# A change to a kernel

A Trainium2 kernel in Tile. Each change is traced through the code before it is run; then its result is given, and at the end why.

## The inputs

From the reference program:

~~~python
D_MODEL = 1024
BATCH = 1
SEQ = 512
DEPTH = 2
N_GROUPS = 4
HEADS = 4
HEAD_DIM = 64
D_GROUP = HEADS * HEAD_DIM
D_MIX = N_GROUPS * D_GROUP
D_FF = 2816
Q_BLOCK = 128
ROPE_THETA = 10000.0
MLA_Q_RANK = 256
MLA_KV_RANK = 128
MLA_D_NOPE = 64
MLA_D_ROPE = 32
MLA_D_V = 64
NSA_CMP_LEN = 32
NSA_CMP_STRIDE = 16
NSA_SEL_LEN = 64
NSA_N_SEL = 8
NSA_N_INIT = 1
NSA_N_LOCAL = 2
NSA_WINDOW = 512
DSA_TOPK = 256
DSA_IDX_HEADS = 8
DSA_IDX_DIM = 32
DN_ALPHA = (2.0 * DEPTH) ** 0.25
DN_BETA = (8.0 * DEPTH) ** -0.25
LN_EPS = 1e-5
RMS_EPS = 1e-6
NEG_INF = -1e30
FORCE_SCORE = 1e4
D_IN = sum(w for _, w in IN_SPLITS)
DEPTH_2 = 1
SSM_EXPAND = 2
SSM_D_INNER = SSM_EXPAND * D_MODEL
SSM_HEAD_DIM = 64
SSM_HEADS = SSM_D_INNER // SSM_HEAD_DIM
SSM_GROUPS = 4
SSM_HEADS_PER_GROUP = SSM_HEADS // SSM_GROUPS
SSM_D_STATE = 128
SSM_CONV = 4
SSM_CHUNK = 128
SSM_BC_DIM = SSM_GROUPS * SSM_D_STATE
SSM_CONV_DIM = SSM_D_INNER + 2 * SSM_BC_DIM
SSM_NORM_GROUP = SSM_D_INNER // SSM_GROUPS
def setup_inputs(seed=0):
    out = dict(first_inputs(seed))
    for name, value in second_inputs(seed + 1).items():
        if name != "x":
            out[name + "_2"] = value
    return out
def setup_inputs(seed=0):
    import zlib
    import numpy as np
    out = dict(_drawn_inputs(seed))
    spreads = {}
    factors = {'mla_q_norm': 6.572,
     'mla_kv_norm': 4.177,
     'group_norm_g': 2.876,
     'ssm_conv_b_2': 4.273,
     'lru_b_r_2': 29.215,
     'lru_b_i_2': 8.0,
     'ssm_norm_w_2': 2.695,
     'lru_conv_b_2': 3.137}
    for name, (base, spread) in spreads.items():
        noise = np.random.default_rng([zlib.crc32(name.encode()), seed]).standard_normal(out[name].shape)
        drawn = base * np.exp(spread * noise) if base else spread * noise
        out[name] = jnp.asarray(drawn.astype(out[name].dtype))
    for name, factor in factors.items():
        out[name] = (out[name] * factor).astype(out[name].dtype)
    return out
~~~

## The kernel

This version passes the check below. Parts that the changes do not touch are left out, as marked.

~~~python
from collections import deque
from contextlib import ExitStack
import numpy as np
import concourse.bass as bass
import concourse.tile as tile
from concourse import mybir
F32 = mybir.dt.float32
F32R = mybir.dt.float32r
BF = mybir.dt.bfloat16
I32 = mybir.dt.int32
AF = mybir.ActivationFunctionType
OP = mybir.AluOpType
AX = mybir.AxisListType
P = 128
S = 512
NT = 4
KD = 8
# ... lines 18 to 24 stand in the diff
_VECS = {}
_NV = [0]
def _vec(name, n):
    _VECS[name] = _NV[0]
    _NV[0] += n
for _l in range(2):
    for _n in ("ln1_g", "ln1_b", "ln2_g", "ln2_b", "ln3_g", "ln3_b", "group_norm_g"):
# ... lines 32 to 35 left out
for _n, _w in (("norm1_w", 8), ("norm2_w", 8), ("norm_f_w", 8), ("b_gate", 16), ("cw", 96), ("cb", 24),
# ... lines 37 to 47 left out
TOK_GROUPS = (("dsa", 1324, 1748), ("dsaq", 1068, 1324), ("mla", 0, 416), ("nsaq", 416, 736), ("nsak", 736, 1068),
              ("sbv", 2260, 2516))
def _col_blocks(w):
    k, c = w.shape
    return w.reshape(k // P, P, c // P, P).transpose(2, 1, 0, 3).reshape(c // P, P, k)
# ... lines 53 to 58 stand in the diff
    f = np.float32
    p = np.arange(P)[:, None]
    j = np.arange(P)[None, :]
    t = np.arange(S).astype(f)
    out = {
        "ident": p == j, "tri": p <= j, "ntri": -(p >= j).astype(f),
        "causal": np.where(j > p, f(NEG), f(0)), "strict": np.where(j <= p, f(NEG), f(0)),
        "ssd": np.where(j < p, f(NEG), f(0)),
    }
    tok = np.arange(NT)[None, :, None] * P + np.arange(P)[:, None, None]
    ok = (16 * np.arange(31) + 31)[None, None, :] <= tok
    out["cmpneg"] = np.where(ok, f(0), f(NEG)).reshape(P, 124)
    out["cmpok"] = ok.reshape(P, 124)
    for d in (64, 32):
        inv = f(10000.0) ** (-np.arange(0, d, 2, dtype=f) / f(d))
        ang = t[:, None] * inv[None, :]
        c, s = np.cos(ang).astype(f), np.sin(ang).astype(f)
        for n, a in ((f"c{d}", np.concatenate([c, c], 1)), (f"s{d}", np.concatenate([-s, s], 1))):
            out[n] = a.reshape(NT, P, d).transpose(1, 0, 2).reshape(P, NT * d)
    return np.concatenate([np.asarray(out[n], f) for n in _CST], axis=1)
def _pair_selectors():
    sel = np.zeros((64, 16, 2, 64), np.float32)
# ... lines 81 to 84 left out
    return sel.reshape(64, 16 * P)
def _layouts(a):
    o = {}
    o["x"] = a["x"][0].T.reshape(KD, P, S).transpose(1, 0, 2)
    ffn_in, ffn_out, grp = [], [], {n: [] for n, _, _ in TOK_GROUPS}
    sbqk, uq, ukv, wc1, wc2, wout = [], [], [], [], [], []
    vec = np.zeros((P, NVEC), np.float32)
    def put(name, v):
# ... lines 93 to 99 stand in the diff
            grp[n].append(_row_blocks(w[:, c0:c1]))
        sbqk.append(_col_blocks(w[:, 1748:2260]))
        uq.append(_row_blocks(a["mla_w_uq"][l]))
        ukv.append(a["mla_w_ukv"][l])
        c1 = [a[f"nsa_cmp_{n}1"][l].reshape(32, 64, 64).transpose(1, 0, 2).reshape(64, 2048) for n in ("wk", "wv")]
        wc1.append(np.concatenate(c1, 0))
        k2, v2 = a["nsa_cmp_wk2"][l], a["nsa_cmp_wv2"][l]
        wc2.append(np.concatenate([np.concatenate([k2, k2], 1), np.concatenate([v2, v2], 1)], 0))
        wout.append(_col_blocks(a["w_out"][l]))
        for n in ("ln1_g", "ln1_b", "ln2_g", "ln2_b", "ln3_g", "ln3_b", "group_norm_g", "mla_q_norm", "mla_kv_norm"):
# ... lines 110 to 116 stand in the diff
        o["g_" + n] = np.stack(grp[n])
    o["sbqk"], o["uq"], o["ukv"], o["wc1"], o["wc2"] = map(np.stack, (sbqk, uq, ukv, wc1, wc2))
    o["wout"] = np.stack(wout)
    w = a["w_in_2"][0]
    o["w_gate"] = _col_blocks(w[:, :2048])
    o["w_z"] = _col_blocks(w[:, 2048:4096])
    o["w_xbc"] = _col_blocks(w[:, 4096:7168])
    o["w_dt"] = _row_blocks(w[:, 7168:7200])
    o["w_lx"] = _col_blocks(w[:, 7200:8480])
    o["w_ly"] = _col_blocks(w[:, 8480:9760])
    o["w_ri"] = np.concatenate([a["lru_w_r_2"][0], a["lru_w_i_2"][0]], 2)
    o["w_ossm"] = _col_blocks(a["w_out_ssm_2"][0])
    o["w_olru"] = _col_blocks(a["w_out_lru_2"][0])
    o["w_o2"] = _col_blocks(a["w_out_2"][0])
    for n in ("norm1_w", "norm2_w", "ssm_norm_w"):
        put(n, _cols(a[n + "_2"][0]))
    put("norm_f_w", _cols(a["norm_f_w_2"]))
    put("b_gate", _cols(a["b_branch_gate_2"][0]))
    put("cw", a["ssm_conv_w_2"][0].reshape(4, 24, P).transpose(2, 1, 0).reshape(P, 96))
    put("cb", _cols(a["ssm_conv_b_2"][0]))
    put("ssm_d", _cols(np.repeat(a["ssm_d_2"][0], 64)))
    put("lw", a["lru_conv_w_2"][0].reshape(4, 10, P).transpose(2, 1, 0).reshape(P, 40))
# ... lines 139 to 142 left out
    put("dt_bias", np.broadcast_to(a["ssm_dt_bias_2"][0][None], (P, 32)))
    put("a_log", np.broadcast_to(a["ssm_a_log_2"][0][None], (P, 32)))
# ... lines 145 to 147 left out
    return {n: np.ascontiguousarray(v) for n, v in o.items()}
class Slot:
    def __init__(self, ap, free, i):
        self.ap_, self.free, self.i = ap, free, i
# ... lines 152 to 159 left out
class Engine:
    def __init__(self, engine):
        self.engine = engine
# ... lines 163 to 168 left out
class Core:
    def __init__(self, nc):
        for n in ("tensor", "vector", "scalar", "gpsimd", "sync"):
            setattr(self, n, Engine(getattr(nc, n)))
def interleave(streams):
    done = [0] * len(streams)
    live = set(range(len(streams)))
    def when(j):
        _, units, start, end = streams[j]
# ... lines 178 to 185 left out
class Outcome:
    def __init__(self, net, g, b):
        self.net = net
        nc = net.nc
        g, b = net.v(g, 0, KD), net.v(b, 0, KD)
        self.cols = net.small("fcol")
        self.gains, self.consts = net.small("fgain"), net.small("fcon")
        self.g2, self.gb = self.cols[:, :KD], self.cols[:, KD:2 * KD]
        g1 = self.cols[:, 2 * KD:3 * KD]
        nc.vector.tensor_tensor(g1, g, g, op=OP.mult)
        nc.vector.tensor_reduce(self.gains[:, 0:1], g1, op=OP.add, axis=AX.X)
        nc.vector.tensor_scalar(self.g2, g1, 2.0, None, op0=OP.mult)
        nc.vector.scalar_tensor_tensor(self.gb, g, 2.0, b, op0=OP.mult, op1=OP.mult)
        nc.vector.tensor_reduce(self.gains[:, 1:2], self.gb, op=OP.add, axis=AX.X)
        nc.vector.tensor_tensor(g1, b, b, op=OP.mult)
        nc.vector.tensor_reduce(self.gains[:, 2:3], g1, op=OP.add, axis=AX.X)
        p = net.ps("fcp")
        nc.tensor.matmul(p[:, :3], net.mean, self.gains[:, :3], start=True, stop=True)
        nc.vector.tensor_scalar(self.consts[:, :3], p[:, :3], 0.5, None, op0=OP.mult)
        self.last = self.consts[:, 4:8].rearrange("p (o k) -> p o k", o=2)
        nc.vector.tensor_scalar(self.last, self.cols[:, :2 * KD].rearrange("p (o k) -> p o k", o=2)[:, :, KD - 2:],
                                1.0 / 1024, None, op0=OP.mult)
        self.g = g
        self.totals = [net.running(n) for n in ("fq", "fg", "fb")]
    def take(self, x, k, c):
        net = self.net
# ... lines 212 to 214 left out
        if k >= KD - 2:
            for t in range(c.start, c.stop, P):
                i = t // P
                mm(self.sums[:, i:i + 1], sq[:, t:t + P], net.part, start=False, stop=True, skip_group_check=True)
                mm(self.sums[:, 4 + i:12 + i:4], x[:, t:t + P], self.last[:, :, k - KD + 2], start=False, stop=True, skip_group_check=True)
            return
        net.add_in(self.totals[0], sq, c)
        for total, gain in zip(self.totals[1:], (self.g2, self.gb)):
            t = net.begin(total)
            if total[1]:
                net.nc.vector.scalar_tensor_tensor(t, x, gain[:, k:k + 1], t, op0=OP.mult, op1=OP.add)
            else:
                net.nc.vector.tensor_scalar(t, x, gain[:, k:k + 1], None, op0=OP.mult)
                total[1].add(0)
        if k == KD - 3:
            self.sums = net.ps("fsums")
            for o, total in enumerate(self.totals):
                for t in range(NT):
                    mm(self.sums[:, 4 * o + t:4 * o + t + 1], total[0][:, t * P:(t + 1) * P], net.part, start=o + t == 0,
                       stop=True, skip_group_check=True)
            self.totals.clear()
    def norm(self, mu, r, c):
        net, tt, stt = self.net, self.net.nc.vector.tensor_tensor, self.net.nc.vector.scalar_tensor_tensor
        n = mu.shape[1]
        q, a, b = (self.sums[:, o + c.start // P:o + c.start // P + n] for o in (0, 4, 8))
        st = net.small("fst")
        v, t = st[:, :n], st[:, 4:4 + n]
        stt(v, mu, self.consts[:, 0:1], a, op0=OP.mult, op1=OP.add)
        tt(v, v, mu, op=OP.mult)
        tt(v, v, q, op=OP.add)
        tt(v, v, r, op=OP.mult)
        stt(t, mu, self.consts[:, 1:2], b, op0=OP.mult, op1=OP.add)
        tt(v, v, t, op=OP.add)
        tt(v, v, r, op=OP.mult)
        net.nc.vector.tensor_scalar(v, v, self.consts[:, 2:3], 1e-6, op0=OP.add, op1=OP.add)
        self.st, self.r = st, net.rsqrt(st, 0, 16, 32, n)
    def spread(self):
# ... lines 252 to 257 stand in the diff
        self.lower = self.nc.vector
        self.cp = ctx.enter_context(tc.tile_pool(name="cp", bufs=1))
        self.ar = ctx.enter_context(tc.tile_pool(name="ar", bufs=1))
        self.wp = ctx.enter_context(tc.tile_pool(name="wp", bufs=1))
        self.sp = ctx.enter_context(tc.tile_pool(name="sp", bufs=1))
        self.pp = ctx.enter_context(tc.tile_pool(name="pp", bufs=1, space=bass.MemoryType.PSUM))
        self.dp = ctx.enter_context(tc.tile_pool(name="dp", bufs=1, space=bass.MemoryType.DRAM))
        self.slots = deque(range(NSLOT))
        self.banks = deque(range(4))
        self.gbanks = deque(range(4, 8))
        self.smalls = deque(range(28))
    def a(self, name, dt=F32):
        i = self.slots.popleft()
        return Slot(self.ar.tile([P, S], dt, name=name, tag=f"s{i}", bufs=1), self.slots, i)
    def ps(self, name):
        i = self.banks.popleft()
        return Slot(self.pp.tile([P, S], F32, name=name, tag=f"b{i}", bufs=1), self.banks, i)
    def pg(self, name):
        i = self.gbanks.popleft()
        return Slot(self.pp.tile([P, S], F32, name=name, tag=f"b{i}", bufs=1), self.gbanks, i)
    def join_banks(self):
        assert len(self.gbanks) == 4
        self.banks.extend(self.gbanks)
        self.gbanks = self.banks
    def part_banks(self):
        assert len(self.banks) == 8
        self.gbanks = deque(self.banks.popleft() for _ in range(4))
    def small(self, name):
        i = self.smalls.popleft()
        return Slot(self.sp.tile([P, 48], F32, name=name, tag=f"m{i}", bufs=1), self.smalls, i)
    def use_tables(self, name):
        with self.tc.issue_after(self.last.ins):
            self.nc.scalar.preload_act_table_set(name)
    def setup(self):
# ... lines 292 to 296 left out
        c = {n: self.cst[:, o:o + w] for n, (o, w) in _CST.items()}
# ... lines 298 to 307 left out
    def setup_later(self):
        nc, c = self.nc, self.c
        with self.tc.issue_after(self.low.ins):
            self.bf = self.cp.tile([P, 4, P], BF, name="bfc")
            for i, n in enumerate(("ident", "causal", "strict", "ssd")):
# ... lines 313 to 317 left out
            nc.vector.tensor_scalar(self.hv, self.vec[:, _VECS["cw"]:_VECS["cw"] + 120], 0.5, None, op0=OP.mult)
            self.ey = self.cp.tile([64, 32], F32R, name="ey")
            nc.vector.tensor_tensor(self.ey, self.ident[:64, :32], self.ident[:64, 32:64], op=OP.add)
    def v(self, name, i=0, n=1):
# ... lines 322 to 328 stand in the diff
        nc = self.nc
        raw = self.wload(src, n)
        hi = self.wp.tile([P, WCH], F32R, name="whi", tag="whi", bufs=4)
        lo = self.wp.tile([P, WCH], F32R, name="wlo", tag="wlo", bufs=4)
# ... lines 333 to 343 stand in the diff
        h, l = self.a(name + "h", F32R), self.a(name + "l", F32R)
        nc.scalar.activation(h, ps, AF.Copy, scale=scale)
        nc.vector.scalar_tensor_tensor(l, ps, scale, h.bitcast(F32), op0=OP.mult, op1=OP.subtract)
        return h, l
    def mm3(self, out, l, r, first, last):
        mm = self.nc.tensor.matmul
        mm(out, l[0], r[0], start=first, stop=False)
        mm(out, l[0], r[1], start=False, stop=False)
        mm(out, l[1], r[0], start=False, stop=last)
    def gemm(self, src, xs, name, m=P):
        out = self.pg(name)
        k, n = 0, len(xs)
        per = min(n, WCH // m)
        parts = -(-n // per)
        per = -(-n // parts)
        while k < n:
            c = min(per, n - k)
            w = self.wchunk(src[:, k * m:(k + c) * m], c * m)
            for i in range(c):
                self.mm3(out[:m], [q[:, i * m:(i + 1) * m] for q in w], xs[k + i], k + i == 0, k + i == n - 1)
            k += c
        return out
    def blocks(self, srcs, xs, name, tail):
        n = len(srcs)
        for m in range(n - tail):
            yield m, ALL, self.gemm(srcs[m], xs, name)
        ws = [(self.kept if m < n - 1 else self.wchunks)(srcs[m], len(xs)) for m in range(n - tail, n)]
        for half in HALVES:
            for i, w in list(enumerate(ws))[::1 if half.start == 0 else -1]:
                out = self.pg(name)
                for k, x in enumerate(xs):
                    self.mm3(out[:, half], w[k], [q[:, half] for q in x], k == 0, k == len(xs) - 1)
                yield n - tail + i, half, out
                del out
    def gemm_head(self, srcs, xs, name, ws=None):
        ws = ws or [self.wchunks(s, len(xs)) for s in srcs]
        outs = [self.pg(name) for _ in srcs]
        for half in HALVES:
            for k, x in enumerate(xs):
                for out, w in zip(outs, ws):
                    self.mm3(out[:, half], w[k], [q[:, half] for q in x], k == 0, k == len(xs) - 1)
        return outs
    def wchunks(self, src, n, m=P, lower=None):
        per = -(-n // -(-n // min(n, WCH // m)))
        out = []
        for k in range(0, n, per):
            c = min(per, n - k)
            w = self.wchunk(src[:, k * m:(k + c) * m], c * m, lower or self.nc.gpsimd)
            out += [[q[:, i * m:(i + 1) * m] for q in w] for i in range(c)]
        return out
    def kept(self, src, n):
        out = []
        for k in range(0, n, 8):
            c = min(8, n - k)
            raw = self.wload(src[:, k * P:(k + c) * P], c * P)
            for j in range(0, c, 4):
                w = min(4, c - j) * P
                hi, lo = self.a("kwh", F32R), self.a("kwl", F32R)
                r = raw[:, j * P:j * P + w]
                self.nc.scalar.copy(hi[:, :w], r)
                self.nc.gpsimd.tensor_tensor(lo[:, :w], r, hi[:, :w].bitcast(F32), op=OP.subtract)
                out += [[q[:, i * P:(i + 1) * P] for q in (hi, lo)] for i in range(w // P)]
        return out
    def gemm_tok(self, src, xs, n, name, head=False):
        outs = [self.pg(f"{name}{t}") for t in range(NT)]
        kn = len(xs)
        if head:
            ws = self.wchunks(src, kn, n)
            for ts in ((0, 1), (2, 3)):
                for k in range(kn):
                    for t in ts:
                        self.mm3(outs[t][:, :n], [q[:, t * P:(t + 1) * P] for q in xs[k]], ws[k], k == 0, k == kn - 1)
            return outs
        k = 0
        per = min(kn, WCH // n)
        while k < kn:
            c = min(per, kn - k)
            w = self.wchunk(src[:, k * n:(k + c) * n], c * n)
# ... lines 422 to 427 left out
    def rsqrt(self, st, v, r, t, w):
# ... lines 429 to 431 left out
        for _ in range(3):
# ... lines 433 to 442 left out
    def token_sums(self, out, q, c, scale, start=True):
        for i, t in enumerate(range(c.start, c.stop, P)):
            self.nc.tensor.matmul(out[:, i:i + 1], q[:, t:t + P], scale[:, :1], start=start, stop=True,
                                  skip_group_check=not start)
# ... lines 447 to 450 left out
    def inv_rms(self, q, scale, eps, c=ALL):
# ... lines 452 to 456 left out
        nc.vector.tensor_scalar(st[:, :n], vp[:, :n], scale, eps, op0=OP.mult, op1=OP.add)
        r = self.rsqrt(st, 0, 16, 32, n)
        rp = self.ps("rbc")
        self.spread(rp, r, n)
        return rp
# ... lines 462 to 477 left out
    def running(self, name):
        return [None, set(), name]
    def begin(self, total):
# ... lines 481 to 489 stand in the diff
        shift, halves, left = None, [], {0: KD, 256: KD}
        for m, c, p in blocks:
            for t in range(c.start, c.stop, 256):
                left[t] -= 1
            nc.vector.scalar_tensor_tensor(x[m][:, c], x[m][:, c], scale, p[:, c], op0=OP.mult, op1=OP.add)
            del p
            if m < 4:
                self.add_in(total, x[m], c)
                if m == 3:
# ... lines 499 to 501 left out
                    for k in range(4):
                        nc.vector.tensor_tensor(x[k], x[k], shift, op=OP.subtract)
                        self.square_in(q, x[k], ALL)
                        if then:
                            fused.take(x[k], k, ALL)
                continue
            nc.vector.tensor_tensor(x[m][:, c], x[m][:, c], shift[:, c], op=OP.subtract)
            if not any(left.values()):
# ... lines 510 to 512 left out
            if then:
                fused.take(x[m], m, c)
            if left[c.start]:
                continue
            n = (c.stop - c.start) // P
            sums = fused.sums[:, 16 + 8 * (c.start // 256):] if then else self.ps("sums")
            self.token_sums(sums, rest[0], c, self.part, not then)
            self.token_sums(sums[:, 4:], q[0], c, self.part, not then)
            st = self.small("lnst")
            mu, v = st[:, :n], st[:, 4:4 + n]
            nc.vector.tensor_scalar(mu, sums[:, :n], -1.0, None, op0=OP.mult)
            nc.vector.tensor_tensor(v, mu, sums[:, :n], op=OP.mult)
            nc.vector.scalar_tensor_tensor(v, sums[:, 4:4 + n], eps, v, op0=OP.add, op1=OP.add)
            r = self.rsqrt(st, 4, 16, 32, n)
            if then:
                fused.norm(mu, r, c)
            nc.vector.tensor_tensor(mu, mu, r, op=OP.mult)
            del sums
            rm = self.ps("rbc")
            self.spread(rm, r, n)
            self.spread(rm[:, 256:], mu, n)
# ... lines 534 to 546 stand in the diff
            nc.vector.tensor_tensor(y, y, rm[:, 256:], op=OP.add)
# ... lines 548 to 553 stand in the diff
                    nc.scalar.activation(y, y, AF.Identity, scale=self.v(g, k), bias=self.v(b, k))
# ... lines 555 to 576 stand in the diff
            nc.vector.scalar_tensor_tensor(x[m][:, c], p[:, c], scale, x[m][:, c], op0=OP.mult, op1=OP.add)
            del p
            self.square_in(q, x[m], c)
# ... lines 580 to 587 stand in the diff
            for k in range(KD):
# ... lines 589 to 610 stand in the diff
        c = self.c[f"c{d2}"][:, t * d2:(t + 1) * d2].rearrange("p (o s d) -> p o s d", o=1, s=2)
        s = self.c[f"s{d2}"][:, t * d2:(t + 1) * d2].rearrange("p (o s d) -> p o s d", o=1, s=2)
        tmp = self.a(name)[:, :nh * d2].rearrange("p (h s d) -> p h s d", h=nh, s=2)
        nc.vector.tensor_tensor(tmp, z[:, :, ::-1, :], s.to_broadcast([P, nh, 2, d]), op=OP.mult)
        nc.vector.tensor_tensor(out, z, c.to_broadcast([P, nh, 2, d]), op=OP.mult)
        nc.vector.tensor_tensor(out, out, tmp, op=OP.add)
    def halves(self, ap, nh):
        return ap.rearrange("p (h s d) -> p h s d", h=nh, s=2)
    def transpose4(self, srcs, name, rows=P):
        out = self.ps(name)
        for t, s in enumerate(srcs):
            self.nc.tensor.transpose(out[:rows, t * P:(t + 1) * P], s, self.ident)
        return out
    def evac(self, ps, name, rows=P, scale=1.0, dt=F32, eng="act"):
        o = self.a(name, dt)
        if eng == "act":
            self.nc.scalar.activation(o[:rows], ps[:rows], AF.Copy, scale=scale)
        else:
            self.nc.vector.tensor_scalar(o[:rows], ps[:rows], scale, None, op0=OP.mult)
        return o
    def softmax_units(self, score, vals, scale, finish):
        nc = self.nc
        for qb in range(NT):
# ... lines 634 to 637 left out
            for h0 in range(0, 4, per):
                hs = range(h0, h0 + per)
                sc = self.ps("sc")
                for i, h in enumerate(hs):
                    score(qb, h, sc[:, i * w:(i + 1) * w], w)
                nc.vector.tensor_reduce(st[:, h0:h0 + per], sc[:, :per * w].rearrange("p (h k) -> p h k", h=per),
                                        op=OP.max, axis=AX.X, negate=True)
                if scale != 1.0:
                    nc.vector.tensor_scalar(st[:, h0:h0 + per], st[:, h0:h0 + per], scale, None, op0=OP.mult)
                p = self.a("sp")
                for i, h in enumerate(hs):
                    nc.scalar.activation(p[:, i * w:(i + 1) * w], sc[:, i * w:(i + 1) * w], AF.Exp, scale=scale,
                                         bias=st[:, h:h + 1], accum_out=st[:, 4 + h:5 + h])
                for k in range(per * (qb + 1)):
                    nc.tensor.transpose(sc[:, k * P:(k + 1) * P], p[:, k * P:(k + 1) * P], self.ident)
                ts = self.a("sts")
# ... lines 654 to 690 left out
    def stack_q(self, q):
        nc = self.nc
        st = []
        for t in range(NT):
            o = self.a("qs", F32R)
            o4 = o.rearrange("p (h b d) -> p h b d", h=4, b=2)
            src = q[t].rearrange("p (h d) -> p h d", h=4)
# ... lines 698 to 702 left out
    def stack_k(self, k):
        nc = self.nc
        st = []
        for t in range(NT):
            o = self.a("kst", F32R)
            src = k[t][:, None, :].to_broadcast([P, 2, 64])
            hi = o[:, :P].rearrange("p (b d) -> p b d", b=2)
# ... lines 710 to 714 left out
    def proj(self, src, xs, n, name, head=False):
# ... lines 716 to 724 left out
    def proj_pairs(self, src, xs, name):
        banks = [self.pg(f"{name}{i}") for i in range(2)]
        for k, w in enumerate(self.wchunks(src, len(xs), 256)):
            for t in range(NT):
                out = banks[t // 2][:, (t % 2) * 256:(t % 2 + 1) * 256]
                l = [q[:, t * P:(t + 1) * P] for q in xs[k]]
                for i, (a, b) in enumerate(((0, 0), (0, 1), (1, 0))):
                    self.nc.tensor.matmul(out, l[a], w[b], start=k + i + t % 2 == 0, stop=k == len(xs) - 1 and i == 2,
                                          skip_group_check=True)
        return [self.evac(b, name, eng=("act", "dve")[i]) for i, b in enumerate(banks)]
    def index_scores(self, z):
# ... lines 736 to 739 left out
        for t in range(NT):
# ... lines 741 to 746 left out
            src = ri[:, None, 256:288].to_broadcast([P, 2, 32])
            nc.vector.tensor_copy(kk[:, 0:2], src)
            nc.vector.tensor_tensor(kk[:, 2:4], src, kk[:, 0:2].bitcast(F32), op=OP.subtract)
            if t:
                qt = []
                for i in range(2):
                    qi = self.a("qi", F32R)
                    q4 = qi.rearrange("p (h b i) -> p h b i", h=4, b=4)
                    src = ri[:, i * P:(i + 1) * P].rearrange("p (h i) -> p h i", h=4)
# ... lines 756 to 808 left out
        nc, io = self.nc, self.io
# ... lines 810 to 839 left out
    def compress(self, l, zt):
        nc, io = self.nc, self.io
# ... lines 842 to 871 left out
        hr = self.a("hr")
# ... lines 873 to 881 left out
    def compressed(self, qt, cmp, gt, y4):
# ... lines 883 to 885 left out
        for qb in range(NT):
# ... lines 887 to 907 left out
            ts = self.a("cts")
# ... lines 909 to 956 left out
    def mix(self, l, xs):
        nc, io = self.nc, self.io
        self.use_tables("natural_log_exp_and_others")
        self.lower = nc.gpsimd
# ... lines 961 to 1051 left out
        def nsa():
            qt, kts, vs, cmp = nsa_in
            nsa_in.clear()
# ... lines 1055 to 1062 left out
        self.join_banks()
        interleave([(latent(), 11, 0.0, 0.3), (prepare(), 9, 0.0, 0.3), (nsa(), 26, 0.3, 1.0),
                    (self.stick_breaking(sq, sk, zv, Y), 20, 0.3, 1.0), (dsa(), 11, 0.6, 1.0)])
        self.part_banks()
        ys = []
# ... lines 1068 to 1076 stand in the diff
        t = self.a(name)
        e, d, s, q = (t[:, i * w:(i + 1) * w] for i in range(4)) if w <= 128 else None
        nc.vector.scalar_tensor_tensor(e, v, -1.0, v, op0=OP.mult, op1=OP.min)
        nc.scalar.activation(e, e, AF.Exp)
# ... lines 1081 to 1091 left out
    def conv(self, p, w, b, name):
        nc = self.nc
        y = self.a(name)
        nc.scalar.activation(y, p, AF.Identity, scale=w[:, 3:4], bias=b)
# ... lines 1096 to 1103 left out
    def spill(self, tiles, name):
        d = self.dp.tile([P, len(tiles), S], F32, name=name)
        for i, t in enumerate(tiles):
            self.nc.sync.dma_start(d[:, i], t)
        tiles.clear()
        return d
    def fetch(self, d, i, name):
        t = self.a(name)
        self.nc.scalar.dma_start(t, d[:, i])
        return t
# ... lines 1114 to 1120 left out
    def recurrent(self, xs):
        nc, io = self.nc, self.io
        sp8 = self.rates
        rs, ius, gys = [], [], []
        def gates(j, u, us):
# ... lines 1126 to 1131 left out
            last = nc.scalar.activation(i, pi, AF.Sigmoid, bias=self.v("b_i", j))
# ... lines 1133 to 1136 left out
        first = self.gemm_head([io["w_lx"][0], io["w_ly"][0], io["w_lx"][1]], xs, "plx")
        before = None
        for j in range(10):
# ... lines 1140 to 1152 left out
            last = nc.scalar.activation(q, q, AF.Sigmoid, scale=2.0 * (2.0 / np.pi) ** 0.5)
# ... lines 1154 to 1156 left out
        last = gates(9, *before)
# ... lines 1158 to 1161 left out
        def gate(i, after):
# ... lines 1163 to 1167 left out
        for j in range(10):
# ... lines 1169 to 1177 left out
            if j < KD:
                t, last = gate(j, sigmoids)
                nc.sync.dma_start(ds[:, j], t)
                del t
        ys = []
        with self.tc.issue_after(last.ins), self.tc.issue_after(decay.ins):
            for j in range(10):
                a, t = rs[j]
                last = nc.scalar.activation(t, t, AF.Sqrt)
# ... lines 1187 to 1200 left out
    def ssd(self, xs):
        nc, io = self.nc, self.io
# ... lines 1203 to 1205 left out
        raw = self.evac(self.gemm(io["w_dt"], xs, "pdt", m=32), "dtr", rows=32)
# ... lines 1207 to 1240 left out
        ys = []
        for g in range(4):
# ... lines 1243 to 1292 left out
            for p in range(4):
                yd = self.ps("yd")
                for i in range(2):
                    r = 2 * p + i
                    h = 8 * g + r
                    rp = self.ps("rp")
# ... lines 1299 to 1302 left out
                    for c in range(NT):
                        nc.scalar.activation(lm[:, c * P:(c + 1) * P], rp[:, c * P:(c + 1) * P], AF.Exp,
                                             bias=ncs[:, c * 32 + h:c * 32 + h + 1])
# ... lines 1306 to 1324 left out
                pz = self.gemm(io["w_z"][4 * g + p], xs, "pz")
                t = self.a("tz")
                nc.scalar.activation(t, pz, AF.Tanh, scale=0.5)
# ... lines 1328 to 1332 left out
                yg.append(y)
                del y, s, t, pz
            del cb, ct, xdt, st, sel, selr
            rp = self.inv_rms(q, 1.0 / 512, 4e-6)
            for p in range(4):
                nc.vector.tensor_tensor(yg[p], yg[p], rp, op=OP.mult)
                ys.append(self.split_scaled(yg[p], self.v("ssm_norm_w", 4 * g + p), "ysp"))
            del yg, rp, q
        return ys
    def second(self, x, xs):
        nc, io = self.nc, self.io
        dx = self.spill(x, "dx")
        self.lower = nc.gpsimd
        dl, ds = self.recurrent(xs)
        ys = self.ssd(xs)
        self.lower = nc.vector
        xs.clear()
        o = []
        for m in range(KD):
            p = self.gemm(io["w_ossm"][m], ys, "pos")
            g, l = self.fetch(ds, m, "fg"), self.fetch(dl, m, "fl")
            nc.vector.scalar_tensor_tensor(g, g, 1.0, p, op0=OP.add, op1=OP.mult)
            nc.vector.tensor_tensor(g, g, l, op=OP.add)
            o.append(self.split(g, "o2"))
# ... lines 1357 to 1385 stand in the diff
    with ExitStack() as ctx:
        Net(tc, ctx, io).run()
def kernel(**inputs):
    import concourse.bacc as bacc
    from concourse.bass_utils import run_bass_kernel_spmd
    arrays = {f"in_{n}_dram": v for n, v in _layouts({n: np.asarray(v) for n, v in inputs.items()}).items()}
    nc = bacc.Bacc("TRN2", target_bir_lowering=False, num_devices=1)
    io = {n[3:-5]: nc.dram_tensor(n, v.shape, mybir.dt.from_np(v.dtype), kind="ExternalInput").ap()
          for n, v in arrays.items()}
    io["out"] = nc.dram_tensor("out_0_dram", (P, KD, S), F32, kind="ExternalOutput").ap()
# ... lines 1396 to 1399 left out
    return np.ascontiguousarray(got.transpose(2, 1, 0).reshape(1, S, KD * P))
~~~

## The check

Each version is built for the chip and then run in the instruction-level simulator with its race detector on. The run must end, and the outputs must be finite and agree with the reference within bounds. A version can fail by a data race, a semaphore race, a deadlock, NaN or inf, wrong values, a read of memory that it has not written, or a refusal by the build. The simulator fills memory that was never written with NaN and refuses most reads of bytes that still belong to an earlier tile. Tile gives a tile its slot at its first write; tiles of one tag take their slots in the order in which the code first writes them, while other ready work may be reordered; a deadlock over slots is found when the kernel is built.

## Change 1, to the kernel above

~~~diff
--- before.py
+++ after.py
@@ -18,7 +18,7 @@
 ALPHA = 2.0 ** 0.5
 NEG = -1e30
 SENT = -3e38
-NSLOT = 73
+NSLOT = 67
 ALL = slice(0, S)
 HALVES = (slice(0, 256), slice(256, S))
 WCH = 1024
@@ -53,6 +53,13 @@
 def _row_blocks(w):
     k, c = w.shape
     return w.reshape(k // P, P, c).transpose(1, 0, 2).reshape(P, k // P * c)
+def _units(gate, up):
+    out = []
+    for w in (gate, up):
+        k, c = w.shape
+        q = w.reshape(2, k // 2 // P, P, c // 2 // P, 2, P)
+        out.append(q.transpose(3, 0, 2, 4, 1, 5).reshape(c // 2 // P, 2, P, k))
+    return np.concatenate(out, 1).transpose(0, 2, 1, 3).reshape(c // 2 // P, P, 4 * k)
 def _cols(v):
     return v.reshape(-1, P).T
 def _constants():
@@ -93,7 +100,7 @@
         vec[:, _VECS[name]:_VECS[name] + v.shape[1]] = v
     for l in range(2):
         for i in (1, 2):
-            ffn_in.append(np.concatenate([_col_blocks(a[f"ffn{i}_w1"][l]), _col_blocks(a[f"ffn{i}_w3"][l])], 2))
+            ffn_in.append(_units(a[f"ffn{i}_w1"][l], a[f"ffn{i}_w3"][l]))
             ffn_out.append(_col_blocks(a[f"ffn{i}_w2"][l]))
         w = a["w_in"][l]
         for n, c0, c1 in TOK_GROUPS:
@@ -110,7 +117,7 @@
             put(f"{n}{l}", _cols(a[n][l]))
         pos = a["nsa_cmp_pos"][l].T
         put(f"pos{l}", np.concatenate([pos, pos], 0))
-    ffn_in.append(np.concatenate([_col_blocks(a["w_ffn_in_2"][0][:, :2816]), _col_blocks(a["w_ffn_in_2"][0][:, 2816:])], 2))
+    ffn_in.append(_units(a["w_ffn_in_2"][0][:, :2816], a["w_ffn_in_2"][0][:, 2816:]))
     ffn_out.append(_col_blocks(a["w_ffn_out_2"][0]))
     o["ffn_in"], o["ffn_out"] = np.stack(ffn_in), np.stack(ffn_out)
     for n in grp:
@@ -252,6 +259,84 @@
         rp = self.net.pg("rpb")
         self.net.spread(rp, self.r, self.r.shape[1])
         return rp
+class Unit:
+    def __init__(self, net, src, ahead=False):
+        self.net, self.src, self.ahead = net, src, ahead
+        self.raw, self.kept, self.banks, self.sums = {}, {}, {}, {}
+    def load(self, q, keep=True):
+        if q in self.raw:
+            return self.raw[q]
+        i = "abcd".index(q)
+        raw = self.net.wload(self.src[:, i * WCH:(i + 1) * WCH], WCH)
+        if keep:
+            self.raw[q] = raw
+        return raw
+    def halves(self, raw, lower):
+        net = self.net
+        hi = net.wp.tile([P, WCH], F32R, name="whi", tag="whi", bufs=4)
+        lo = net.wp.tile([P, WCH], F32R, name="wlo", tag="wlo", bufs=4)
+        net.nc.scalar.copy(hi, raw)
+        lower.tensor_tensor(lo, raw, hi.bitcast(F32), op=OP.subtract)
+        return hi, lo
+    def weights(self, p):
+        net, raw = self.net, self.raw
+        dve, pool = net.nc.vector, net.nc.gpsimd
+        if p in self.kept:
+            return self.kept.pop(p)
+        if p == 1:
+            return self.halves(self.load("a", not self.ahead), dve)
+        if p == 2:
+            return self.halves(self.load("b", not self.ahead), pool)
+        if p == 5:
+            s = raw["s"] = net.wp.tile([P, WCH], F32, name="wraw", tag="wraw", bufs=6)
+            c, d, a = (self.load(q) for q in "cda")
+            dve.tensor_tensor(s, c, d, op=OP.add)
+            w = self.halves(s, pool)
+            pool.tensor_tensor(c, a, c, op=OP.subtract)
+            dve.tensor_tensor(s, s, a, op=OP.subtract)
+            return w
+        if p == 6:
+            return self.halves(raw["s"], dve)
+        if p == 3:
+            b = self.load("b")
+            dve.tensor_tensor(b, b, raw["s"], op=OP.subtract)
+            return self.halves(b, dve)
+        return self.halves(raw["c" if p == 7 else "d"], pool)
+    def product(self, p, xs):
+        net, sums = self.net, self.sums
+        nc, tt = net.nc, net.nc.vector.tensor_tensor
+        hi, lo = self.weights(p)
+        place = {5: "c", 3: "c", 2: "b"}.get(p, "a")
+        if place not in self.banks:
+            self.banks[place] = net.pg("pu")
+        bank = self.banks[place]
+        fresh = p in (1, 2, 5)
+        for f in range(2):
+            for k, (x, c) in enumerate(xs):
+                w = slice((4 * f + k) * P, (4 * f + k + 1) * P)
+                for j, (l, r) in enumerate(((hi, x[0]), (hi, x[1]), (lo, x[0]))):
+                    nc.tensor.matmul(bank[:, HALVES[f]], l[:, w], r[:, c], start=fresh and f + k + j == 0,
+                                     stop=f == 1 and k == 3 and j == 2, skip_group_check=True)
+        if p in (1, 5, 6):
+            s = sums[p] = net.a(f"su{p}")
+            nc.scalar.copy(s, bank)
+        elif p in (2, 3):
+            s = sums[{2: 1, 3: 6}[p]]
+            tt(s, bank, s, op=OP.add)
+            nc.scalar.activation(s, s, AF.Silu)
+            del self.banks[place]
+        elif p == 7:
+            tt(sums[5], bank, sums[5], op=OP.add)
+            self.out = [net.a("hr") for _ in range(2)]
+            for o, h in zip(self.out, HALVES):
+                tt(o[:, HALVES[1]], sums[6][:, h], sums[5][:, h], op=OP.mult)
+            del sums[5], sums[6]
+        else:
+            for o, h in zip(self.out, HALVES):
+                tt(o[:, HALVES[0]], sums[1][:, h], bank[:, h], op=OP.mult)
+            self.banks.clear()
+            sums.clear()
+            return self.out
 class Net:
     def __init__(self, tc, ctx, io):
         self.tc, self.nc, self.io = tc, Core(tc.nc), io
@@ -322,7 +407,7 @@
         o = _VECS[name] + i
         return self.vec[:, o:o + n]
     def wload(self, src, n):
-        raw = self.wp.tile([P, WCH], F32, name="wraw", tag="wraw", bufs=3)
+        raw = self.wp.tile([P, WCH], F32, name="wraw", tag="wraw", bufs=6)
         self.nc.sync.dma_start(raw[:, :n], src)
         return raw
     def wchunk(self, src, n, lower=None):
@@ -333,11 +418,11 @@
         nc.scalar.copy(hi[:, :n], raw[:, :n])
         (lower or self.lower).tensor_tensor(lo[:, :n], raw[:, :n], hi[:, :n].bitcast(F32), op=OP.subtract)
         return hi, lo
-    def split(self, x, name):
+    def split(self, x, name, lower=None, c=ALL):
         nc = self.nc
         h, l = self.a(name + "h", F32R), self.a(name + "l", F32R)
-        self.last = nc.scalar.copy(h, x)
-        self.low = nc.vector.tensor_tensor(l, x, h.bitcast(F32), op=OP.subtract)
+        self.last = nc.scalar.copy(h[:, c], x[:, c])
+        self.low = (lower or nc.vector).tensor_tensor(l[:, c], x[:, c], h[:, c].bitcast(F32), op=OP.subtract)
         return h, l
     def split_scaled(self, ps, scale, name):
         nc = self.nc
@@ -481,9 +566,28 @@
         if total[0] is None:
             total[0] = self.a(total[2])
         return total[0]
+    def quarter_sums(self, ys, i, ops):
+        dve, pool = self.nc.vector, self.nc.gpsimd
+        ts = {n: self.a(f"t{n}") for n in (5, 6, 7, 4)}
+        for o in range(2):
+            k, c = 2 * i + o, HALVES[o]
+            t = {n: q[:, c] for n, q in ts.items()}
+            (a1, a2), (b1, b2) = ([ys[j][:, h] for h in HALVES] for j in (k, k + 4))
+            dve.tensor_tensor(t[5], a2, a1, op=OP.subtract)
+            dve.tensor_tensor(t[6], b2, t[5], op=OP.subtract)
+            pool.tensor_tensor(t[7], b2, a2, op=OP.subtract)
+            pool.tensor_tensor(t[4], b1, t[6], op=OP.subtract)
+        for n, lower in ((5, dve), (6, dve), (7, pool), (4, pool)):
+            q = self.split(ts.pop(n), f"t{n}", lower)
+            ops[n] += [(q, c) for c in HALVES]
+    def quarters(self, xs):
+        ops = {n: [] for n in range(1, 8)}
+        ops[1] = [(q, HALVES[0]) for q in xs[:4]]
+        ops[2], ops[3] = ([(q, c) for q in xs[4:]] for c in HALVES)
+        return ops
     def operands(self):
         return [(self.a(f"x{k}h", F32R), self.a(f"x{k}l", F32R)) for k in range(KD)]
-    def layer_norm(self, blocks, x, scale, g, b, eps, then=None):
+    def layer_norm(self, blocks, x, scale, g, b, eps, then=None, feed=False):
         nc = self.nc
         total, q, rest = self.running("tot"), self.running("qs"), self.running("rest")
         fused = Outcome(self, g, b) if then else None
@@ -534,13 +638,16 @@
             halves.append((c, rm, fused.spread() if then else None))
             del rm
         xs = self.operands()
+        ops = self.quarters(xs) if feed else None
         while halves:
-            self.apply_norm(x, xs, halves.pop(0), g, b, then)
-        return xs
-    def apply_norm(self, x, xs, half, g, b, then):
+            self.apply_norm(x, xs, halves.pop(0), g, b, then, ops)
+        return ops or xs
+    def order(self, c, ops):
+        return (0, 4, 1, 5, 2, 6, 3, 7) if ops and c.start else range(KD)
+    def apply_norm(self, x, xs, half, g, b, then, ops):
         nc = self.nc
         c, rm, q = half
-        for k in range(KD):
+        for k in self.order(c, ops):
             y = x[k][:, c]
             h, l = (o[:, c] for o in xs[k])
             nc.vector.tensor_tensor(y, y, rm[:, :256], op=OP.mult)
@@ -548,6 +655,8 @@
             if then:
                 nc.scalar.activation(y, y, AF.Identity, scale=self.v(g, k), bias=self.v(b, k))
                 self.scaled_operand(y, self.v(then, k), q[:, :256], h, l)
+            elif ops and c.start and k < 4:
+                nc.scalar.activation(y, y, AF.Identity, scale=self.v(g, k), bias=self.v(b, k))
             else:
                 nc.scalar.activation(h, y, AF.Identity, scale=self.v(g, k), bias=self.v(b, k))
                 if k % 2:
@@ -555,22 +664,31 @@
                 else:
                     nc.vector.tensor_scalar(y, y, self.v(g, k), self.v(b, k), op0=OP.mult, op1=OP.add)
                 nc.gpsimd.tensor_tensor(l, y, h.bitcast(F32), op=OP.subtract)
+            if ops and c.start and k in (5, 7):
+                self.quarter_sums(x, k // 2 - 2, ops)
     def scaled_operand(self, x, w, r, h, l):
         nc = self.nc
         y = self.a("rn")[:, :r.shape[1]]
         nc.vector.scalar_tensor_tensor(y, x, w, r, op0=OP.mult, op1=OP.mult)
         nc.scalar.copy(h, y)
         nc.gpsimd.tensor_tensor(l, y, h.bitcast(F32), op=OP.subtract)
-    def rms_end(self, x, xs, q, w, c):
+    def rms_end(self, x, xs, ys, ops, q, w, c):
         nc = self.nc
         rp = self.inv_rms(q, 1.0 / 1024, 1e-6, c)
         n = c.stop - c.start
-        for k in range(KD):
-            self.scaled_operand(x[k][:, c], self.v(w, k), rp[:, :n], *(o[:, c] for o in xs[k]))
+        for k in self.order(c, ops):
+            y = ys[k][:, c]
+            nc.vector.scalar_tensor_tensor(y, x[k][:, c], self.v(w, k), rp[:, :n], op0=OP.mult, op1=OP.mult)
+            if k >= 4 or not c.start:
+                h, l = (o[:, c] for o in xs[k])
+                nc.scalar.copy(h, y)
+                nc.gpsimd.tensor_tensor(l, y, h.bitcast(F32), op=OP.subtract)
+            if c.start and k in (5, 7):
+                self.quarter_sums(ys, k // 2 - 2, ops)
     def rms_norm(self, blocks, x, scale, w, out=None):
         nc = self.nc
         q = self.running("qs")
-        xs, left = [], {0: KD, 256: KD}
+        ops, left = None, {0: KD, 256: KD}
         for m, c, p in blocks:
             for t in range(c.start, c.stop, 256):
                 left[t] -= 1
@@ -580,8 +698,10 @@
             if left[c.start]:
                 continue
             if out is None:
-                xs = xs or self.operands()
-                self.rms_end(x, xs, q[0], w, c)
+                if not ops:
+                    xs, ys = self.operands(), [self.a("rn") for _ in range(KD)]
+                    ops = self.quarters(xs)
+                self.rms_end(x, xs, ys, ops, q[0], w, c)
                 continue
             rp = self.inv_rms(q[0], 1.0 / 1024, 1e-6, c)
             n = c.stop - c.start
@@ -589,22 +709,35 @@
                 nc.vector.scalar_tensor_tensor(x[k][:, c], x[k][:, c], self.v(w, k), rp[:, :n], op0=OP.mult, op1=OP.mult)
                 (nc.sync, nc.scalar)[k % 2].dma_start(out[:, k, c], x[k][:, c])
             del rp
-        return xs
-    def up(self, i, j):
-        return [self.io["ffn_in"][i, j, :, h * 1024:(h + 1) * 1024] for h in range(2)]
-    def ffn(self, i, xs, head=None):
+        return ops
+    def ffn(self, i, ops, x, home, units=()):
         nc, io = self.nc, self.io
-        hid = []
-        first = self.gemm_head(self.up(i, 0) + self.up(i, 1)[:1], xs, "pu", head)
-        for j in range(22):
-            pg, pu = (first.pop(0) if first else self.gemm(w, xs, "pu") for w in self.up(i, j))
-            s = self.a("sl")
-            nc.scalar.activation(s, pg, AF.Silu)
-            nc.vector.tensor_tensor(s, s, pu, op=OP.mult)
-            hid.append(self.split(s, f"h{j}"))
-            del pg, pu, s
-        xs.clear()
+        n = 11
+        plan = [(0, 1), (0, 2), (1, 1), (1, 2)] + [(0, p) for p in (5, 6, 3, 7)] + [(1, 5), (0, 4)] + [(1, p) for p in (6, 3, 7)]
+        for u in range(2, n):
+            plan += [(u, 1), (u, 5), (u, 2), (u - 1, 4), (u, 6), (u, 3), (u, 7)]
+        plan.append((n - 1, 4))
+        units = dict(units)
+        raw, hid = [], []
+        self.join_banks()
+        for u, p in plan:
+            if u not in units:
+                units[u] = Unit(self, io["ffn_in"][i, u], u < 2)
+            hidden = units[u].product(p, ops[p])
+            if u == n - 1:
+                ops[p].clear()
+            if hidden:
+                raw += hidden
+                del hidden, units[u]
+            while raw and len(self.slots) > 8 + 2 * len(units) + 2 * (n - 1 - u):
+                hid.append(self.split(raw.pop(0), "hd", (nc.vector, nc.gpsimd)[len(hid) % 2]))
+        while raw:
+            hid.append(self.split(raw.pop(0), "hd", (nc.vector, nc.gpsimd)[len(hid) % 2]))
+        self.part_banks()
+        self.refill(x, home)
         yield from self.blocks([io["ffn_out"][i, m] for m in range(KD)], hid, "po", 2)
+    def refill(self, x, home):
+        x.extend(self.fetch(home, k, f"X{k}") for k in range(KD))
     def rope(self, out, z, t, nh, d, name="rp"):
         nc = self.nc
         d2 = 2 * d
@@ -1068,9 +1201,10 @@
         for g in range(4):
             ys += self.group_out([y(g, t) for t in range(NT)], lambda i: self.v(f"group_norm_g{l}", 2 * g + i), f"ys{g}")
         return ys
-    def mixer(self, l, xs):
+    def mixer(self, l, xs, x, home):
         ys = self.mix(l, xs)
         self.lower = self.nc.vector
+        self.refill(x, home)
         yield from self.blocks([self.io["wout"][l, m] for m in range(KD)], ys, "pw", 4)
     def softplus(self, v, w, name):
         nc = self.nc
@@ -1357,29 +1491,39 @@
             del g, l, p
         ys.clear()
         x = [self.fetch(dx, k, f"xr{k}") for k in range(KD)]
-        xs = self.rms_norm(self.blocks([io["w_o2"][m] for m in range(KD)], o, "po2", 4), x, 0.5, "norm2_w")
+        ops = self.rms_norm(self.blocks([io["w_o2"][m] for m in range(KD)], o, "po2", 4), x, 0.5, "norm2_w")
         o.clear()
-        self.rms_norm(self.ffn(4, xs), x, 1.0, "norm_f_w", out=io["out"])
+        home = self.spill(x, "dy")
+        self.rms_norm(self.ffn(4, ops, x, home), x, 1.0, "norm_f_w", out=io["out"])
     def start(self):
-        x, xs, head = [], [], []
-        srcs = self.up(0, 0) + self.up(0, 1)[:1]
+        x, xs = [], []
+        units = {u: Unit(self, self.io["ffn_in"][0, u], True) for u in range(2)}
         for k in range(KD):
             x.append(self.a(f"X{k}"))
             self.nc.sync.dma_start(x[k], self.io["x"][:, k, :])
-            if k in (0, 2, 4):
-                head.append(self.wchunks(srcs[k // 2], KD, lower=self.nc.vector))
-            xs.append(self.split(x[k], f"x{k}"))
+            if k in (0, 4):
+                p = 1 + k // 4
+                units[0].kept[p] = units[0].weights(p)
+            xs.append(self.split(x[k], f"x{k}", c=ALL if k >= 4 else HALVES[0]))
+        ops = self.quarters(xs)
+        for i in range(2):
+            self.quarter_sums(x, i, ops)
         self.setup()
         self.setup_later()
-        return x, xs, head
+        return ops, units
     def first(self):
-        x, xs, head = self.start()
+        ops, units = self.start()
+        x, home = [], self.io["x"]
         for l in range(2):
-            xs = self.layer_norm(self.ffn(2 * l, xs, None if l else head), x, 2 * ALPHA, f"ln1_g{l}", f"ln1_b{l}", 4e-5)
-            xs = self.layer_norm(self.mixer(l, xs), x, ALPHA, f"ln2_g{l}", f"ln2_b{l}", 1e-5)
-            xs = self.layer_norm(self.ffn(2 * l + 1, xs), x, 2 * ALPHA, f"ln3_g{l}", f"ln3_b{l}", 4e-5,
-                                 then="norm1_w" if l else None)
-        return x, xs
+            xs = self.layer_norm(self.ffn(2 * l, ops, x, home, () if l else units), x, 2 * ALPHA, f"ln1_g{l}", f"ln1_b{l}", 4e-5)
+            home = self.spill(x, f"dx{3 * l}")
+            ops = self.layer_norm(self.mixer(l, xs, x, home), x, ALPHA, f"ln2_g{l}", f"ln2_b{l}", 1e-5, feed=True)
+            home = self.spill(x, f"dx{3 * l + 1}")
+            ops = self.layer_norm(self.ffn(2 * l + 1, ops, x, home), x, 2 * ALPHA, f"ln3_g{l}", f"ln3_b{l}", 4e-5,
+                                  then="norm1_w" if l else None, feed=not l)
+            if not l:
+                home = self.spill(x, "dx2")
+        return x, ops
     def run(self):
         self.second(*self.first())
 def build(tc, io):
~~~

### Trace

1. Hunks in order.
- `NSLOT` 73→67: arena tags s0..s66.
- `_units` and its two callers: `ffn_in` becomes [5, 11, 128, 4096].
- `Unit`: tags wraw, whi, wlo, banks through `pg`, arena slots su1, su5, su6, hr.
- wraw bufs 3→6.
- `split` gains `lower` and `c`.
- `quarter_sums`, `quarters`: seven operand lists.
- `layer_norm`, `apply_norm`, `rms_end`, `rms_norm`: new k order, no split of half 1 for k<4.
- `ffn`: product plan, joined banks, `refill`.
- `mixer`, `second`, `start`, `first`: x is spilled to DRAM (dx0..dx4, dy) and fetched back.

2. Space. wraw grows by 3×4096 = 12288 bytes per partition and the arena shrinks by 6×2048 = 12288. The total is unchanged.

3. Layout. `q` is (khalf 2, kk 4, p, unit 11, f 2, col); `transpose(3, 0, 2, 4, 1, 5)` gives (unit, khalf, p, f, kk, col). After the concatenation a, b are the gate's k halves and c, d the up halves. The column block is 4f+kk, which matches `slice((4 * f + k) * P, ...)`.

4. Algebra. Do the seven products rebuild gate and up? Write x1, x2 for the k halves, with token halves 0 and 1.
- t5 = a2−a1, t6 = b2−t5, t7 = b2−a2, t4 = b1−t6.
- Weights: p5 uses c+d, p6 c+d−a, p3 b−(c+d−a), p7 a−c, p4 d.
- Gate half 0 = P1+P2, formed in `sums[1]`.
- Bank a after p6 is P1+P6, copied to `sums[6]`. Bank c holds P5+P3. Their sum is gate half 1.
- Bank a after p7 is P1+P6+P7. Adding `sums[5]` gives up half 1.
- p4 adds d·(b1−t6), the negated Winograd T4, so bank a becomes up half 0.
- Check on the a2 coefficient of up half 1: P5 gives c+d, P6 gives −(c+d−a), P7 gives −(a−c). The sum is c, as required.
- `out[f]` is hidden block 2u+f, the order `ffn_out` expects.
The in-place updates of `s`, `c` and `b` come after the calls that read the old values, and Tile tracks those dependencies.

5. PSUM bits. `start=fresh and f + k + j == 0` fires once per bank. The Trainium skill, "PSUM — Partial Sum Buffer", states that such a matmul clears the written bits of the whole bank, and that later ones overwrite where the bit is clear. So f=1, k=0 overwrites columns 256:512. Products 6, 7, 4 and 3 add onto set bits, since each unit owns its banks and the ScalarE copies leave the bits alone. Each `tt` has at most one PSUM input, and every `pool` operand is in SBUF.

6. Banks. At (u,2) the live banks are a of u−1 and a, c, b of u, which is 4 of 8. `del self.banks[place]` and `self.banks.clear()` drop all of them before `assert len(self.banks) == 8`. `Outcome`'s `p` is a local that is gone before the generator starts.

7. Can wraw deadlock with 6 slots?
- (0,5): c, d, a, s = 4. (0,3) adds b, a being finished.
- (1,5): d0 plus 4 = 5.
- Middle unit: d of u−1, then a, c, d, s = 5, and b at (u,2), a being finished, is again 5. (u−1,4) then reads d of u−1 and needs no new wraw tile.
- Last unit: (10,4) reads d only.
The peak is 5 of the 6 slots. The two `kept` whi/wlo pairs made in `start` are consumed by (0,1) and (0,2), the first two plan entries.

8. Unwritten bytes. `xs[k][:, 256:]` for k<4 is never written, and `ops[1]` reads only `HALVES[0]`. In half 1 the order is 0, 4, 1, 5, then `quarter_sums` i=0 reads blocks 0, 4, 1, 5; after 2, 6, 3, 7, i=1 reads those. Both halves are final by then, and each `ops[n]` ends with four entries in k order. `hr` gets half 1 at p7 and half 0 at p4, before its split. `x` is refilled before the first `yield`.

9. A leak. `units = dict(units)` copies the dict, so `first` still holds units 0 and 1, and their `self.out` keeps 4 arena slots until `first` returns. Does the deque run dry? In `ffn`: 67−32 operands−4 = 31 free. Unsplit, 20 `hr` plus 5 for the last unit leave 6. The split loop only runs above `8 + 2 * len(units) + 2 * (n - 1 - u)`, so it adapts. After the plan: 44 hid + 8 x + 4 = 56.

10. `kept(src, 22)` then takes 6 pairs, 12 slots, and 56+12 = 68 exceeds 67 if slices keep a `Slot` alive. The body of `Slot` is left out. The printed `self.st, self.r = st, net.rsqrt(...)` and the `(q, c)` pairs in `ops` keep the parent explicitly, which points to slices not holding it. In that reading each pair returns to the deque at the next rebinding and `popleft` never fails.

11. With about 8 slots free, the last kept tiles reuse tags of the first ones. Is that a cycle? The first tile is released after block 6's k=0..3 matmuls in both halves. The `pg` rotation gives m0..m5 = A B C D A B, then C, D, A, B. Block 6's half 1 lands in B, which is free once m5 is consumed. Those matmuls depend on nothing later, and ready work may be reordered, so the printed lines force no cycle.

12. `rms_norm` in `second`, where the leak is gone: o 16 + x 8 + xs 16 + ys 8 + q 1 = 49. The first `quarter_sums` ends at 57. The second takes 4 (61), and its splits peak at 63, 64, 65, 66. One slot of 67 is spare.

13. `first` no longer rebinds `xs` after the mixer. Whether `mix` clears it lies in omitted lines; uncleared, 16 more slots would not fit in step 9.

14. DRAM. `spill` writes `d[:, i]` and `fetch` reads the same pool tile, an ordering Tile draws. `io["x"][:, k]` has the same shape. The names dx0..dx4, dx and dy are distinct.

15. Weighing. Algebra, layout, PSUM bits, wraw slots and first reads all close on printed lines. No fault is certain on every schedule. The possible ones, in the order met, are an empty slot deque at `kept` in the first `ffn` (a refusal) and then a slot deadlock there. Both hang on unseen lines. The riskiest new access is the f=1 matmul without start, closed by `start=fresh and f + k + j == 0` on a bank the unit owns. The forecast is a pass, with a thin slot margin.

Verdict before the run: it passes the check (chance of passing: 57 in 100).

### Result

The version deadlocked.

~~~text
DeadlockException: Deadlock detected!
Tile kwh_22462 (needed by I-22464, InstTensorCopy from kernel.py::173) is waiting for a slot of tag 's13' of pool 'ar' (bufs=1); all of that tag's slots are held by kwh_22438.
Tile kwl_22459 (needed by I-22461, InstTensorTensor from kernel.py::173) is waiting for a slot of tag 's26' of pool 'ar' (bufs=1); all of that tag's slots are held by kwl_22439.
Tile po_22767 (needed by I-22768, InstMatmult from kernel.py::173) is waiting for a slot of tag 'b6' of pool 'pp' (bufs=1); all of that tag's slots are held by po_22484.
Tile whi_23240 (needed by I-23242, InstTensorCopy from kernel.py::173) is waiting for a slot of tag 'whi' (without tag= or offset=, a tile's tag is its name) of pool 'wp' (bufs=4); all of that tag's slots are held by whi_23031, whi_23037, whi_23043, whi_23220.
Tile wraw_23410 (needed by I-23411, InstDMACopy from kernel.py::173) is waiting for a slot of tag 'wraw' (without tag= or offset=, a tile's tag is its name) of pool 'wp' (bufs=6); all of that tag's slots are held by wraw_22456, wraw_23238, wraw_23275, wraw_23314, wraw_23334, wraw_23371.
If the tiles on a line above must be live at the same time, raise bufs= for their tag or give some of them another tag.
  line 1540, in kernel: with tile.TileContext(nc) as tc:
~~~

## Trying a fix

Steps 9 to 11 found it: the copy `dict(units)` leaves four slots with `first`. `kwl_22459` and `kwh_22462` (fifth and sixth pairs) wait for the first pair, `kwl_22439` and `kwh_22438`, read last by `po_22767`, whose `b6` `po_22484` holds. Step 11's rotation misses the `rpb` of `then`. The emptied dict must be the caller's.

~~~diff
--- before.py
+++ after.py
@@ -718,5 +718,5 @@
             plan += [(u, 1), (u, 5), (u, 2), (u - 1, 4), (u, 6), (u, 3), (u, 7)]
         plan.append((n - 1, 4))
-        units = dict(units)
+        units = units or {}
         raw, hid = [], []
         self.join_banks()
~~~

`del units[u]` now empties the dict that `first` holds, so four slots return. The reuse order in the message fits likely nine free slots at `kept`; thirteen would cover its twelve takes, so block 6's first half needs no slot of its own first pair. Later scratch tiles may still wait for kept ones, but only after that bank can be read. Slot rotation and split times shift everywhere, and `second` may hide another deadlock. Chance of passing: 73 in 100.

The patched version passed the check.

The run confirms that returning the four leaked slots ends the deadlock; the patched version was not run on a chip. The patch cures the fault, adds no order and gives up no part of the change. "Steps 9 to 11 found it" is too generous: step 11 concluded that the lines "force no cycle". The counts nine and thirteen rest partly on left-out lines. `kept` still returns slots early, another place to mend.

## Why change 1 failed

The rule, from the check: with `bufs=1` a tile waits until its tag's holder is released. A slice in `out` does not hold its `Slot`, so `kept` may hand a tag out again while the second token half has still to read it. Before the change `NSLOT = 73` and no leaked `hr` left 73−44−8 = 21 slots before the norm's running tiles, more than the 12 that `kept(src, 22)` takes.

On a chip. The build stops while the instructions are being ordered, so no program exists and nothing reaches a chip.

The trace in hindsight. Step 11 asked the right question and closed it wrongly: "Block 6's half 1 lands in B, which is free once m5 is consumed." It ran one rotation for all five `ffn` calls, as if only `po` tiles drew from `pg` during the tail. The printed `halves.append((c, rm, fused.spread() if then else None))` and `rp = self.net.pg("rpb")` take a bank between half 0 and half 1 and hold it. For the `then` call the order is C, D, `rpb` A, B, C, so block 6's half 1 returns to the bank of its half 0.

Step 9 found the leak but weighed it only against an empty deque. Step 15's placing of the deadlock in the first `ffn` is likely wrong, since ids near 22400 point to a later call. Its "No fault is certain on every schedule" was false: steps 9 and 10 leave 67−56 = 11 slots for 12 kept tiles, before the norm's running tiles, so the deque empties or a tag wraps, and the wrapped cycle in the `then` call does not depend on the schedule.

To carry over. When a change shrinks a hand-managed free list or leaks from it, check helpers that return slices of tiles read twice: if their tags wrap, run the PSUM bank rotation for every caller, counting the banks that the consumer of the generator takes between yields.
